# A change to a kernel

A Trainium2 kernel in raw Bass. Each change is traced through the code before it is run; then its result is given, and at the end why.

## The inputs

From the reference program:

~~~python
D_MODEL = 1024
BATCH = 1
SEQ = 256
DEPTH = 2
DEC_BATCH = 1
DEC_SEQ = 256
PAST_LEN = 128
GRID_W = 64
N_MIXERS = 2
N_RWKV = (DEPTH + 1) // 2
N_ATTN = DEPTH // 2
RW_HEAD = 64
RW_HEADS = D_MODEL // RW_HEAD
LORA_W = 64
LORA_A = 64
LORA_V = 32
LORA_G = 128
GN_EPS = 64e-5
AT_HEAD = 128
AT_QH = D_MODEL // AT_HEAD
AT_KVH = 2
AT_GROUP = AT_QH // AT_KVH
Q_BLOCK = 128
ROPE_THETA = 10000.0
D_FF = 2816
NORM_EPS = 1e-6
F32 = jnp.float32
kernel_name = 'hybrid_rwkv7_axial_gqa_encoder'
_drawn_inputs = setup_inputs
def setup_inputs(seed: int = 0) -> dict:
    key = jax.random.key(seed)
    ks = iter(jax.random.split(key, 48))
    D, F, H, N = D_MODEL, D_FF, RW_HEADS, RW_HEAD
    NR, NA = N_RWKV, N_ATTN
    def nrm(shape, scale):
        return jax.random.normal(next(ks), shape, F32) * scale
    def uni(shape, lo, hi):
        return jax.random.uniform(next(ks), shape, F32, lo, hi)
    qkv_w = (AT_QH + 2 * AT_KVH) * AT_HEAD
    return {
        'x_prompt': nrm((BATCH, SEQ, D), 1.0),
        'x_sample': nrm((DEC_BATCH, DEC_SEQ, D), 1.0),
        'c_prompt': nrm((BATCH, D), 1.0),
        'c_sample': nrm((DEC_BATCH, D), 1.0),
        'ada_w': nrm((DEPTH, D, 6 * D), 0.5 * D ** -0.5),
        'ada_b': nrm((DEPTH, 6 * D), 0.02),
        'norm_g': 1.0 + nrm((DEPTH, 4, D), 0.02),
        'rw_mu': uni((NR, 6, D), 0.0, 1.0),
        'rw_rkv': nrm((NR, 3, D, D), D ** -0.5),
        'rw_w0': uni((NR, 2, D), -6.0, -1.0),
        'rw_wA': nrm((NR, 2, D, LORA_W), D ** -0.5),
        'rw_wB': nrm((NR, 2, LORA_W, D), 0.1 * LORA_W ** -0.5),
        'rw_a0': nrm((NR, 2, D), 0.1),
        'rw_aA': nrm((NR, 2, D, LORA_A), D ** -0.5),
        'rw_aB': nrm((NR, 2, LORA_A, D), 0.1 * LORA_A ** -0.5),
        'rw_gA': nrm((NR, D, LORA_G), D ** -0.5),
        'rw_gB': nrm((NR, LORA_G, D), LORA_G ** -0.5),
        'rw_kk': 0.85 + nrm((NR, D), 0.02),
        'rw_ka': 1.0 + nrm((NR, D), 0.02),
        'rw_rk': nrm((NR, H, N), 0.1),
        'rw_lnx': jnp.stack([1.0 + nrm((NR, D), 0.02), nrm((NR, D), 0.02)], axis=1),
        'rw_o': nrm((NR, D, D), D ** -0.5),
        'rw_v0': nrm((NR - 1, D), 0.1),
        'rw_vA': nrm((NR - 1, D, LORA_V), D ** -0.5),
        'rw_vB': nrm((NR - 1, LORA_V, D), LORA_V ** -0.5),
        'at_qkv': nrm((NA, D, qkv_w), D ** -0.5),
        'at_qk_g': 1.0 + nrm((NA, 2, AT_HEAD), 0.02),
        'at_o': nrm((NA, D, D), D ** -0.5),
        'ffn_up': nrm((DEPTH, D, 2 * F), D ** -0.5),
        'ffn_conv_w': nrm((DEPTH, 3, F), 3 ** -0.5),
        'ffn_conv_b': nrm((DEPTH, F), 0.02),
        'ffn_down': nrm((DEPTH, F, D), F ** -0.5),
    }
def setup_inputs(seed=0):
    import zlib
    import numpy as np
    out = dict(_drawn_inputs(seed))
    spreads = {}
    factors = {'norm_g': 2.855,
     'rw_wA': 38.657,
     'rw_wB': 37.186,
     'rw_a0': 4.645,
     'rw_aA': 4.864,
     'rw_aB': 4.948,
     'rw_kk': 38.84,
     'rw_ka': 4.883,
     'at_qk_g': 8.0,
     'ffn_conv_b': 7.969}
    for name, (base, spread) in spreads.items():
        noise = np.random.default_rng([zlib.crc32(name.encode()), seed]).standard_normal(out[name].shape)
        drawn = base * np.exp(spread * noise) if base else spread * noise
        out[name] = __import__('jax').numpy.asarray(drawn.astype(out[name].dtype))
    for name, factor in factors.items():
        out[name] = (out[name] * factor).astype(out[name].dtype)
    return out
~~~

## The kernel

This version passes the check below. Parts that the changes do not touch are left out, as marked.

~~~python
from contextlib import ExitStack
import numpy as np
import concourse.bass as bass
from concourse import mybir
F32 = mybir.dt.float32
F32R = mybir.dt.float32r
ALU = mybir.AluOpType
ACT = mybir.ActivationFunctionType
AX_X = mybir.AxisListType.X
P = 128
D = 1024
KT = D // P
NSEQ = 2
SEQ = 256
TOK = NSEQ * SEQ
# ... lines 16 to 19 left out
NDIR = 2
C = 64
NCH = TOK // C
CPS = SEQ // C
LEVELS = 5
# ... lines 25 to 35 left out
C_QKG = C_PAIR + KT * NPP
# ... lines 37 to 39 left out
K_BLK = K_ONES + P
K_ID = K_BLK + P
K_GM = K_ID + P
K_NT = K_GM + NDIR * P
K_M1 = K_NT + NDIR * C
K_LV = K_M1 + NDIR * C
K_RES = K_LV + NDIR * LEVELS * C
K_COS = K_RES + TOK
# ... lines 48 to 54 stand in the diff
    t = np.zeros((P, NCONST), np.float32)
    t[:, K_ONES:K_ONES + P] = 1.0 / D
    head = np.arange(P) // HEAD
    t[:, K_BLK:K_BLK + P] = (head[:, None] == head[None, :]) / HEAD
    t[:, K_ID:K_ID + P] = np.eye(P)
    i = np.arange(C)
    for n in range(NDIR):
        before = (i[:, None] < i[None, :]) if n == 0 else (i[:, None] > i[None, :])
        upto = before | (i[:, None] == i[None, :])
        gm = np.concatenate([before, upto], 1)
        t[:, K_GM + n * P:K_GM + (n + 1) * P] = np.concatenate([gm, gm], 0)
        t[:, K_NT + n * C:K_NT + (n + 1) * C] = np.tile(before.T, (2, 1))
        same = lambda b: (i[:, None] // b) == (i[None, :] // b)
        t[:, K_M1 + n * C:K_M1 + (n + 1) * C] = np.tile((before.T & same(2)) | np.eye(C, dtype=bool), (2, 1))
        for l in range(LEVELS):
            b = 2 ** (l + 1)
            m = (before & same(2 * b) & ~same(b)) | np.eye(C, dtype=bool)
            o = K_LV + (n * LEVELS + l) * C
            t[:, o:o + C] = np.tile(m, (2, 1))
    t[:, K_RES:K_RES + TOK] = (np.arange(TOK) % C != 0)
    tok = np.arange(SEQ)
    npair = AH // 4
    inv = ROPE_THETA ** (-np.arange(npair, dtype=np.float32) / npair)
    ang = np.concatenate([(tok // GRID_W)[:, None] * inv, (tok % GRID_W)[:, None] * inv], -1).astype(np.float32)
    t[:, K_COS:K_COS + SEQ] = np.tile(np.cos(ang).T, (2, 1))
    t[:, K_SIN:K_SIN + SEQ] = np.concatenate([np.sin(ang).T, -np.sin(ang).T], 0)
    t[:, K_EPS] = NORM_EPS
# ... lines 82 to 87 stand in the diff
    ctx = ExitStack()
    ADA = 3
# ... lines 90 to 93 left out
    with ctx:
        sb = lambda name, shape: ctx.enter_context(nc.sbuf_tensor(name, shape, F32))
        sem = lambda name: ctx.enter_context(nc.semaphore(name))
        x_res = sb("x_res", [P, KT, TOK])
        pt = sb("pt", [P, NPARAM])
        ct = sb("ct", [P, NCONST])
# ... lines 100 to 105 left out
        sx = sb("sx", [P, 2, NDIR, NSEQ, P])
# ... lines 107 to 140 left out
        ps = ctx.enter_context(nc.psum_tensor("ps", [P, 8, 512], F32))
        xr, xk, xv = (big[:, n * KT * TOK:(n + 1) * KT * TOK].rearrange("p (k t) -> p k t", k=KT) for n in range(3))
        mix_out = xr
        h_in = h_pad[:, :, :, 1:SEQ + 1]
        off = [0]
# ... lines 146 to 168 stand in the diff
        t_a1, t_b1, s_exc, s_inc, t_bonn, t_bon = (tile(ring[:, 1, :], n) for n in range(6))
        kbn = xt[:, 0:2048].rearrange("p (n c s) -> p n c s", n=NDIR, c=NCH)
        arn = xt[:, 2048:4096].rearrange("p (n c s) -> p n c s", n=NDIR, c=NCH)
# ... lines 172 to 175 left out
        sq2 = (gm_flat[:, 0:TOK], gm_flat[:, TOK:2 * TOK])
        NTMP = 4
# ... lines 178 to 184 stand in the diff
        att_hi = ff_hi[:, 0:KT, :]
        FU = NSEQ * (SEQ + 2)
# ... lines 187 to 189 left out
        out_sum = sx[:, 0, :, :, :].rearrange("p n q i -> p (n q i)")
# ... lines 191 to 209 left out
        ident = ct[:, K_ID:K_ID + P]
# ... lines 211 to 217 left out
        chunks = lambda ap: ap.rearrange("p (c t) -> p c t", c=NCH)
        pc = lambda n: pcur[:, n:n + 1]
        halves = ((0, C), (C, P))
# ... lines 221 to 226 left out
        pe_tick, act_tick, dve_tick, pool_tick = sem("pe_tick"), sem("act_tick"), sem("dve_tick"), sem("pool_tick")
# ... lines 228 to 254 left out
        sys, sys_in, gram, gram_in = sem("sys"), sem("sys_in"), sem("gram"), sem("gram_in")
        tr, tr_in, ident_in = sem("tr"), sem("tr_in"), sem("ident_in")
        xmm, xev, mmm, mev = (pair_of(n) for n in ("xmm", "xev", "mmm", "mev"))
        tmm, tev, fmm, fev = (pair_of(n) for n in ("tmm", "tev", "fmm", "fev"))
        x0_mm, x0_ev, u_mm, u_ev = (pair_of(n) for n in ("x0_mm", "x0_ev", "u_mm", "u_ev"))
        s_mm, s_ev = pair_of("s_mm"), pair_of("s_ev")
        y_mm, y_cp, y_in = sem("y_mm"), sem("y_cp"), sem("y_in")
# ... lines 262 to 278 left out
            def wait(self, n=None):
                if self.n:
                    self.eng.wait_ge(self.own, self.n if n is None else n)
# ... lines 282 to 377 left out
        def _(pe):
            mm, tp = nc.tensor.matmul, nc.tensor.transpose
# ... lines 380 to 485 left out
            def pair(p, before, after):
                a, b = p + 1, p - 1
                w = ring[:, 0, :]
                def next_keys(k):
                    if k == 0:
                        pe.wait_ge(pair_in, 16 * a + 16)
                        later(bon_in, 2 * a)
                    last = mm(ps[:, 7, :], w[:, D + k * P:D + (k + 1) * P], xk[:, k], start=(k == 0), stop=(k == KT - 1))
                    if k == KT - 1:
                        last.then_inc(projected, 1)
                def next_key_squares():
                    pe.wait_ge(evac, 8 * a + 2)
                    mm(ps[:, 7, :], blk, t_sq, start=True, stop=True).then_inc(head_sum, 1)
                def next_lora(f, n):
                    lo, hi = halves[n]
# ... lines 501 to 531 left out
                def next_bonus():
                    pe.wait_ge(evac, 8 * a + 7)
                    pe.wait_ge(bon_in, 2 * a + 1)
                    mm(ps[:, 7, :], blk, t_sq, start=True, stop=True).then_inc(head_sum, 1)
                def group_norm(step):
                    if step == 0:
                        later(norm_root, p + 1)
                        mm(ps[:, 6, :], blk, o_res[:, b, :], start=True, stop=True).then_inc(mean_mm, 1)
                    elif step == 1:
                        pe.wait_ge(dev_sq, b + 1)
                        mm(ps[:, 6, :], blk, c_sq, start=True, stop=True).then_inc(var_mm, 1)
                    else:
                        if after:
                            pe.wait_ge(evac, 8 * a + 4)
# ... lines 546 to 553 stand in the diff
                        for lo, hi in halves:
# ... lines 555 to 610 stand in the diff
                        next_inputs(l)
                    if l == 2 and before:
                        group_norm(2)
                    for n in range(NDIR):
# ... lines 615 to 683 stand in the diff
            def first_inputs():
                w = ring[:, 0, :]
                pe.wait_ge(pair_in, 16)
                def wide(bank, n, src):
                    return product(ps[:, bank, :], w[:, n * D:(n + 1) * D], src)
                def second(bank, f, n):
                    lo, hi = halves[n]
                    mm(ps[:, bank, :], w[lo:hi, (24 + f) * P:(25 + f) * P], lora[lo:hi, f, :],
# ... lines 692 to 697 left out
                mm(ps[:, 6, :], blk, t_sq, start=True, stop=True).then_inc(head_sum, 1)
# ... lines 699 to 702 left out
                mm(ps[:, 7, :], blk, t_sq, start=True, stop=True).then_inc(head_sum, 1)
# ... lines 704 to 709 left out
            mm(ps[:, 6, :], blk, o_res[:, KT - 1, :], start=True, stop=True).then_inc(mean_mm, 1)
            pe.wait_ge(dev_sq, KT)
            mm(ps[:, 2, :], blk, c_sq, start=True, stop=True).then_inc(var_mm, 1)
            pe.wait_ge(gated, KT - 1)
            pe.wait_ge(gate_in, 16 * KT)
            mm(ps[:, 7, :], gbt[:], lora[:, 2, :], start=True, stop=True).then_inc(gate_mm, 1)
# ... lines 716 to 721 left out
            pe.sem_inc(a_pv, 1)
            for m, bank in enumerate((0, 1, 6, 7)):
                piece(w.n + m, m % 2, ps[:, bank, :], att_hi, h_lo, KT, fresh=(m == 0))
                if m >= KVH:
                    pe.wait_ge(a_ev, m - KVH + 1)
                    mm(ps[:, 2 + m - KVH, :], ones, asq[m - KVH], start=True, stop=True).then_inc(a_ss, 1)
# ... lines 728 to 735 left out
            def query_squares(h, s):
                pe.wait_ge(a_ev, KVH + h + 1)
                pe.wait_ge(a_rt, h + KVH - 1)
                mm(ps[:, 2 + s, :], ones, asq[s], start=True, stop=True).then_inc(a_ss, 1)
# ... lines 740 to 789 left out
        def _(act):
            A = nc.scalar.activation
            norms = [0]
            gq, gk = pt[:, C_QKG:C_QKG + 1], pt[:, C_QKG + 1:C_QKG + 2]
# ... lines 794 to 844 left out
            def mlp(l, last_mlp):
                def late_columns(i, s):
                    m = TOK // P
                    act.wait_ge(late_cols[s], i + 1)
                    A(mod[:, bass.ds(m * (ADA_COLS + s) + 2 * m * i, m), :],
                      ps[:, 6 + s, 0:2 * m].rearrange("p (m q) -> p m q", m=m), ACT.Copy).then_inc(late_taken[s], 1)
                def up_round(i, cols, late=False):
                    for s in range(2):
# ... lines 853 to 864 left out
                        for x in range(2):
                            if late and s == 0:
                                act.wait_ge(late_done[x], i + 1)
                                A(late_rows[x], ps[:, 6 + x, :], ACT.Copy).then_inc(late_row[x], 1)
                            elif late:
                                late_columns(i, x)
                def down_round(i, ahead):
                    for s in range(2):
                        for h in range(2):
                            n = w.n + NRAW * i + 2 * s + h
                            used(n)
                            if h == 1:
                                output_squares(2 * i + s, s, ps[:, 4 + s, :])
                                A(o_res[:, bass.ds(2 * i + s, 1), :], ps[:, 4 + s:5 + s, :], ACT.Copy).then_inc(copied, 1)
# ... lines 879 to 894 left out
            def ada(i):
                def columns_out(n):
                    act.wait_ge(ada_cols, ADA * i + n + 1)
                    m = TOK // P
                    A(mod[:, bass.ds(ADA * m * i + m * n, m), :], ps[:, 4 + n, 0:2 * m].rearrange("p (m q) -> p m q", m=m),
                      ACT.Copy).then_inc(ada_taken, 1)
                for n in range(ADA):
                    act.wait_ge(ada_done[n], i + 1)
                    A(ada_rows[n], ps[:, n, :], ACT.Copy).then_inc(ada_row, 1)
# ... lines 904 to 915 left out
            A(lora[:, 0, :], ps[:, 1, :], ACT.Tanh)
# ... lines 917 to 923 stand in the diff
                    act.wait_ge(projected, 6 * a + count)
                    A(dst, ps[:, bank, :], ACT.Sigmoid, bias=pc(col)).then_inc(evac, 1)
                if step == 0:
# ... lines 927 to 930 left out
                    A(t_k, ps[:, bk, :], ACT.Copy).then_inc(evac, 1)
# ... lines 932 to 941 left out
                elif step == 5:
                    act.wait_ge(projected, 6 * a + 5)
                    A(t_r, ps[:, br, :], ACT.Copy).then_inc(evac, 1)
                    sigmoid(6, s_w[1], bw1, 1)
                elif step == 6:
                    act.wait_ge(pair_used, a + 1)
                    A(t_v, ps[:, bv, :], ACT.Copy).then_inc(evac, 1)
                else:
# ... lines 950 to 953 left out
                    act.wait_ge(expd, 6 * a + 3 * n + 2)
# ... lines 955 to 966 stand in the diff
                    A(c_sq, o_res[:, b, :], ACT.Square).then_inc(dev_sq, 1)
# ... lines 968 to 981 stand in the diff
                    if after:
# ... lines 983 to 999 stand in the diff
                        next_inputs(a, 6)
                    if after and j == 3:
                        next_inputs(a, 8)
                act.wait_ge(y_mm, 2 * CPS * (p + 1))
                act.sem_inc(act_tick, 1)
                A(o_res[:, p, :], ps[:, 0, :], ACT.Copy).then_inc(y_cp, 1)
# ... lines 1006 to 1015 left out
            A(c_b_last, ps[:, 2, :], ACT.Sqrt, bias=ct[:, K_EPS + 1:K_EPS + 2]).then_inc(var_root, 1)
# ... lines 1017 to 1031 left out
            for g in range(KVH):
                used(w.n + KVH + g)
                high(w.n + 2 * KVH + g, g, w.slot[g] + 1)
                A(qh[g], ps[:, 6 + g, :], ACT.Copy).then_inc(v_tr, 1)
            w.add(2 * KVH)
            def root_of(n, s):
                act.wait_ge(a_ss, n + 1)
                act.wait_ge(a_q, n - 1)
                A(ars[s], ps[:, 2 + s, :], ACT.Sqrt, scale=float(D // AH), bias=ct[:, K_EPS:K_EPS + 1]).then_inc(a_rt, 1)
# ... lines 1041 to 1046 left out
            for x in range(KVH):
                act.wait_ge(a_ss, x + 1)
                A(ars[x], ps[:, 2 + x, :], ACT.Sqrt, scale=float(D // AH), bias=ct[:, K_EPS:K_EPS + 1]).then_inc(a_rt, 1)
            for s in range(2):
                query(s, s, 1)
                act.wait_ge(a_tr, s + 1)
                A(vh[:, s, :, :], ps[:, 4 + s, :].rearrange("p (b d) -> p b d", b=4), ACT.Copy).then_inc(v_in, 1)
# ... lines 1054 to 1090 left out
        def _(dve):
# ... lines 1092 to 1192 left out
            for s in range(2):
                dve.sem_inc(taken[s], 1)
            dve.sem_inc(copied, NRAW)
            dve.sem_inc(ada_taken, ADA)
            for s in range(2):
                dve.sem_inc(late_taken[s], 1)
            dve.sem_inc(out_sq_added, 2)
            dve.sem_inc(a_o, 2)
# ... lines 1201 to 1211 left out
            for k in range(KT):
# ... lines 1213 to 1218 left out
                for n, dst in ((0, xr), (2, xk), (3, xv)):
                    own(V.scalar_tensor_tensor(seqs(dst[:, k, :]), seqs(x_res[:, k, :]), mu(n, k), h_in[:, k],
# ... lines 1221 to 1228 left out
                                           ALU.add).then_inc(mixed, 1)
                    n_ring += 1
# ... lines 1231 to 1237 stand in the diff
                V.tensor_copy(pcur[:, NPP:NPP + 2], derived[:, bass.ds(a, 1), :].squeeze(1)).then_inc(pcols, 1)
                dve.wait_ge(pcols, a + 1)
# ... lines 1240 to 1258 left out
            def bonus(a, step):
# ... lines 1260 to 1263 left out
                else:
# ... lines 1265 to 1268 left out
                    V.scalar_tensor_tensor(t_bonn, ps[:, 7, :], float(HEAD), t_v, ALU.mult, ALU.mult).then_inc(bon_in, 1)
# ... lines 1270 to 1285 left out
            def last_products(a):
# ... lines 1287 to 1289 left out
                V.tensor_tensor(arn[:, 1, :, C:P], chunks(t_r), chunks(s_inc), ALU.mult).then_inc(prep, 1)
            def centre(b, bank):
                dve.wait_ge(mean_mm, b + 1)
                V.tensor_tensor(o_res[:, b, :], o_res[:, b, :], ps[:, bank, :], ALU.subtract).then_inc(centred, 1)
# ... lines 1294 to 1311 left out
            def pair(p, before, after):
                a, b = p + 1, p - 1
# ... lines 1314 to 1329 stand in the diff
                    pair_columns(a)
                for l in range(LEVELS):
                    for n in range(NDIR):
                        dve.wait_ge(xmm[n], LEVELS * p + l + 1)
# ... lines 1334 to 1343 stand in the diff
                        finish(b, 1)
# ... lines 1345 to 1347 left out
                        rates(a)
# ... lines 1349 to 1376 stand in the diff
                        elif j == 1:
# ... lines 1378 to 1386 left out
            dve.sem_inc(gate_mm, 1)
# ... lines 1388 to 1424 left out
            def normalise(x, dst, n):
# ... lines 1426 to 1428 left out
                V.tensor_tensor(dst, rot[x], ars[x], ALU.mult).then_inc(a_q, 1)
# ... lines 1430 to 1475 left out
        def _(pool):
            own = Own(pool, pool_own)
            G = nc.gpsimd
# ... lines 1479 to 1484 left out
            def high_input(hi):
                for k in range(0, KT, 2):
                    pool.wait_ge(scaled_used, norms[0] * KT + k + 1)
                    G.tensor_copy(seqs(hi[:, k, :]), h_in[:, k]).then_inc(h_high, 1)
# ... lines 1489 to 1511 left out
            def post_norm(src):
# ... lines 1513 to 1515 left out
                for k in range(KT):
# ... lines 1517 to 1520 left out
                    G.tensor_tensor(tmp4[k % NTMP], src[:, k, :], rs, ALU.mult).then_inc(out_scaled, 1)
                norms[0] += 1
            G.memset(sx[:], 0.0)
            G.memset(h_pad[:, :, :, 0:1], 0.0)
# ... lines 1525 to 1533 stand in the diff
                own.wait()
                own(G.tensor_tensor(t_a[1], t_a[1], t_k, ALU.mult))
                own.wait()
                G.tensor_tensor(t_sq, t_a[0], t_a[1], ALU.add).then_inc(kd_sum, 1)
                pool.wait_ge(kd_sum, a + 1)
                pool.wait_ge(scanned, a + 1)
                G.tensor_tensor(s_exc, s_inc, s_w[0], ALU.subtract).then_inc(cum, 1)
                pool.wait_ge(cum, 2 * a + 1)
            def products(a, n):
# ... lines 1543 to 1545 left out
                own(G.tensor_tensor(kbn[:, n, :, 0:C], chunks(t_a[n]), chunks(s_e2), ALU.mult))
# ... lines 1547 to 1553 left out
            def carry(p, first=False):
# ... lines 1555 to 1557 left out
                pool.sem_inc(pool_tick, 1)
                own(G.tensor_copy(pend[:], pendn[:]))
                own.wait()
                G.tensor_copy(ar, arn).then_inc(carried, 1)
            def keep_bonus(p):
                pool.wait_ge(bon_in, 2 * p + 2)
                pool.sem_inc(pool_tick, 1)
                G.tensor_copy(t_bon, t_bonn).then_inc(bon_copied, 1)
            def pair(p, before, after):
                a = p + 1
                carry(p, not before)
# ... lines 1569 to 1581 stand in the diff
                keep_bonus(p)
                pool.wait_ge(bon_copied, p + 1)
                if after:
                    next_keys(a)
                    products(a, 0)
                    products(a, 1)
            next_keys(0)
# ... lines 1589 to 1673 left out
~~~

## The check

Each version is built for the chip and then run in the instruction-level simulator with its race detector on. The run must end, and the outputs must be finite and agree with the reference within bounds. A version can fail by a data race, a semaphore race, a deadlock, NaN or inf, wrong values, a read of memory that it has not written, or a refusal by the build. The simulator fills memory that was never written with NaN and refuses most reads of bytes that still belong to an earlier tile.

## Change 1, to the kernel above

~~~diff
--- before.py
+++ after.py
@@ -48,7 +48,8 @@
 K_SIN = K_COS + SEQ
 K_EPS = K_SIN + SEQ
 K_SEL = K_EPS + 2
-NCONST = K_SEL + NSEQ
+K_EYE = K_SEL + NSEQ
+NCONST = K_EYE + C
 CG = 32
 NCG = P // CG
 def constants():
@@ -82,6 +83,7 @@
     t[:, K_EPS + 1] = GN_EPS
     for q in range(NSEQ):
         t[q::CG, K_SEL + q] = 1.0
+    t[:, K_EYE:K_EYE + C] = np.tile(np.eye(C), (2, 1))
     return t
 def encoder_trunk(nc, xT, cT, params, consts, ada_w, lora_a, pair_w, gate_w, rw_o, at_kv, at_q, at_o,
                   ffn_up, ffn_down, yT):
@@ -146,23 +148,26 @@
         def part(n):
             off[0] += n
             return scan[:, off[0] - n:off[0]]
-        kb = part(2048).rearrange("p (n c s) -> p n c s", n=NDIR, c=NCH)
+        kb_flat = part(2048)
+        kb = kb_flat.rearrange("p (n f c s) -> p n f c s", n=NDIR, f=2, c=NCH)
         ar = part(2048).rearrange("p (n c s) -> p n c s", n=NDIR, c=NCH)
         gm_flat = part(4096)
-        gm = gm_flat.rearrange("p (n h c s) -> p n h c s", n=NDIR, h=2, c=NCH)
-        wv = part(1024).rearrange("p (c i) -> p c i", c=NCH)
-        nt = part(2048).rearrange("p (n c s) -> p n c s", n=NDIR, c=NCH)
-        mt = part(2048).rearrange("p (n c s) -> p n c s", n=NDIR, c=NCH)
+        gk = gm_flat[:, 0:2048].rearrange("p (n c s) -> p n c s", n=NDIR, c=NCH)
+        gb = gm_flat[:, 2048:3072].rearrange("p (n c s) -> p n c s", n=NDIR, c=NCH)
+        vt = gm_flat[:, 3072:3584].rearrange("p (c i) -> p c i", c=NCH)
+        ut = part(1024).rearrange("p (n c i) -> p n c i", n=NDIR, c=NCH)
+        nt = part(2048)[:, 0:1024].rearrange("p (n c s) -> p n c s", n=NDIR, c=NCH)
+        mt = part(2048)[:, 0:1024].rearrange("p (n c s) -> p n c s", n=NDIR, c=NCH)
         mc_flat = part(1024)
         mc = mc_flat.rearrange("p (n c s) -> p n c s", n=NDIR, c=NCH)
         xc_flat = part(1024)
         xc = xc_flat.rearrange("p (n c s) -> p n c s", n=NDIR, c=NCH)
-        x0s = xc_flat[0:C, 0:2 * NSEQ * P].rearrange("p (n q i) -> p n q i", n=NDIR, q=NSEQ)
+        x0s = xc_flat[:, 0:2 * NSEQ * C].rearrange("p (n q i) -> p n q i", n=NDIR, q=NSEQ)
         stmp = mc_flat[:, 0:2 * NSEQ * C].rearrange("p (n q i) -> p n q i", n=NDIR, q=NSEQ)
         ht = h_pad[:, :, :, :].rearrange("p k q t -> p (k q t)")
         xt = x_res[:, :, :].rearrange("p k t -> p (k t)")
         tile = lambda area, n: area[:, n * TOK:(n + 1) * TOK]
-        mf = ht[0:C, 0:4 * TOK].rearrange("p (n c h t) -> p n c h t", n=NDIR, c=NCH, h=2)
+        mf = ht[:, 0:2 * TOK].rearrange("p (n c t) -> p n c t", n=NDIR, c=NCH)
         c_sq, c_b = tile(ht, 0), tile(ht, 1)
         c_b_last = tile(xt, 0)
         t_r, t_v, t_nkk, s_e2 = (tile(ht, n) for n in range(4, 8))
@@ -178,7 +183,7 @@
         tmp4 = tuple(gm_flat[:, n * TOK:(n + 1) * TOK] for n in (2, 3, 5, 7))
         rs = gm_flat[:, 4 * TOK:5 * TOK]
         hsum = gm_flat[:, 6 * TOK:7 * TOK]
-        mixb = kb.rearrange("p n c s -> p (n c s)")
+        mixb = kb_flat
         mix4 = tuple(mixb[:, n * TOK:(n + 1) * TOK] for n in range(4))
         arf = ar.rearrange("p n c s -> p (n c s)")
         h_lo = h_lo_pad[:, :, :, 1:SEQ + 1]
@@ -546,8 +551,6 @@
                         pe.wait_ge(gate_in, 16 * b + 16)
                         mm(ps[:, 7, :], gbt[:], lora[:, 2, :], start=True, stop=True).then_inc(gate_mm, 1)
                 pe.wait_ge(prep, 2 * p + 2)
-                if before:
-                    pe.wait_ge(s_ev[0], (CPS - 1) * p)
                 pe.sem_inc(pe_tick, 1)
                 for n in range(NDIR):
                     for c in range(NCH):
@@ -555,56 +558,59 @@
                             last = mm(ps[lo:hi, 2 + n, c * C:(c + 1) * C], arn[lo:hi, n, c, 0:C], kbn[lo:hi, n, c, C:P],
                                       start=True, stop=True)
                     last.then_inc(sys, 1)
-                for g in range(8):
-                    n, h, q = g // 4, (g // 2) % 2, g % 2
+                for g in range(6):
                     bank = (4, 5, 0, 1)[g % 4]
                     if g == 2 and before:
                         pe.wait_ge(y_in, b + 1)
                     if g >= 4:
-                        pe.wait_ge(gram_in, 8 * p + g - 3)
-                    lo, hi = halves[h]
-                    for c in range(4):
-                        last = mm(ps[:, bank, c * P:(c + 1) * P], kbn[lo:hi, n, 4 * q + c, :], arn[lo:hi, n, 4 * q + c, :],
-                                  start=True, stop=True)
+                        pe.wait_ge(gram_in, 6 * p + g - 3)
+                    pe.sem_inc(pe_tick, 1)
+                    for c in range(NCH if g >= 4 else 4):
+                        for lo, hi in halves:
+                            if g < 4:
+                                n, cc = g // 2, 4 * (g % 2) + c
+                                last = mm(ps[lo:hi, bank, c * P:(c + 1) * P], kbn[lo:hi, n, cc, 0:C], arn[lo:hi, n, cc, :],
+                                          start=True, stop=True)
+                            else:
+                                n = g - 4
+                                last = mm(ps[lo:hi, bank, c * C:(c + 1) * C], kbn[lo:hi, n, c, C:P], arn[lo:hi, n, c, C:P],
+                                          start=True, stop=True)
                     last.then_inc(gram, 1)
                     if after:
-                        next_keys(g)
+                        for k in ((0,), (1,), (2,), (3,), (4, 5), (6, 7))[g]:
+                            next_keys(k)
                 if before:
                     group_norm(0)
-                for g in range(6):
-                    bank = (4, 5, 0, 1)[g % 4]
+                for g in range(5):
+                    bank = (0, 1, 4, 5)[g % 4]
                     if g < 4:
-                        pe.wait_ge(gram_in, 8 * p + 5 + g)
+                        pe.wait_ge(gram_in, 6 * p + 3 + g)
                     else:
-                        pe.wait_ge(tr_in, 6 * p + g - 3)
-                        pe.sem_inc(pe_tick, 1)
-                    for c in range(4):
-                        if g < 4:
-                            last = tp(ps[:, bank, c * P:(c + 1) * P], kbn[:, g // 2, 4 * (g % 2) + c, :], ident)
-                        else:
-                            cc = 4 * (g - 4) + c
-                            last = tp(ps[0:C, bank, c * P:(c + 1) * P], t_v[:, cc * C:(cc + 1) * C], ident)
+                        pe.wait_ge(tr_in, 5 * p + 1)
+                    pe.sem_inc(pe_tick, 1)
+                    for c in range(NCH):
+                        for lo, hi in halves:
+                            src = kbn[lo:hi, g // 2, c, (g % 2) * C:(g % 2 + 1) * C] if g < 4 else t_v[lo:hi, c * C:(c + 1) * C]
+                            last = mm(ps[lo:hi, bank, c * C:(c + 1) * C], src, ident[lo:hi, lo:hi], start=True, stop=True)
                     last.then_inc(tr, 1)
-                pe.wait_ge(tr_in, 6 * p + 6)
                 for n in range(NDIR):
                     pe.wait_ge(ident_in, 2 * p + n + 1)
+                    pe.sem_inc(pe_tick, 1)
                     for c in range(NCH):
-                        last = tp(ps[:, 2 * n + c // 4, (c % 4) * P:(c % 4 + 1) * P], mt[:, n, c, :], ident)
-                    last.then_inc(tmm[n], 1)
+                        for lo, hi in halves:
+                            last = mm(ps[lo:hi, 2 + n, c * C:(c + 1) * C], mt[lo:hi, n, c, :], ident[lo:hi, lo:hi],
+                                      start=True, stop=True)
+                    last.then_inc(mmm[n], 1)
+                pe.wait_ge(tr_in, 5 * p + 5)
                 for l in range(LEVELS):
                     for n in range(NDIR):
                         pe.wait_ge(mev[n], LEVELS * p + l + 1)
                         pe.sem_inc(pe_tick, 1)
                         for c in range(NCH):
                             for lo, hi in halves:
-                                last = mm(ps[lo:hi, 4 + n, c * C:(c + 1) * C], nt[lo:hi, n, c, lo:hi], mc[lo:hi, n, c, :],
+                                last = mm(ps[lo:hi, 4 + n, c * C:(c + 1) * C], nt[lo:hi, n, c, :], mc[lo:hi, n, c, :],
                                           start=True, stop=True)
                         last.then_inc(xmm[n], 1)
-                    if l > 0:
-                        for n in range(NDIR):
-                            for c in range(NCH):
-                                last = tp(ps[0:C, 2 * n + c // 4, (c % 4) * P:(c % 4 + 1) * P], mc[:, n, c, :], ident)
-                            last.then_inc(tmm[n], 1)
                     if l == 1 and before:
                         group_norm(1)
                     if after:
@@ -615,69 +621,105 @@
                         if l > 0:
                             pe.wait_ge(tev[n], (LEVELS - 1) * p + l)
                         pe.wait_ge(xev[n], LEVELS * p + l + 1)
+                        pe.sem_inc(pe_tick, 1)
+                        for c in range(NCH):
+                            for lo, hi in halves:
+                                last = mm(ps[lo:hi, 4 + n, c * C:(c + 1) * C], mt[lo:hi, n, c, :], xc[lo:hi, n, c, :],
+                                          start=True, stop=True)
+                        last.then_inc(mmm[n] if l < LEVELS - 1 else fmm[n], 1)
                         if l < LEVELS - 1:
-                            pe.sem_inc(pe_tick, 1)
                             for c in range(NCH):
                                 for lo, hi in halves:
-                                    last = mm(ps[lo:hi, 4 + n, c * C:(c + 1) * C], mt[lo:hi, n, c, lo:hi],
-                                              xc[lo:hi, n, c, :], start=True, stop=True)
-                            last.then_inc(mmm[n], 1)
-                        else:
-                            pe.sem_inc(pe_tick, 1)
-                            for c in range(NCH):
-                                for h, (lo, hi) in enumerate(halves):
-                                    last = mm(ps[0:C, 2 * n + h, c * C:(c + 1) * C], mt[lo:hi, n, c, lo:hi], xc[lo:hi, n, c, :],
+                                    last = mm(ps[lo:hi, 2 + n, c * C:(c + 1) * C], xc[lo:hi, n, c, :], mt[lo:hi, n, c, :],
                                               start=True, stop=True)
-                            last.then_inc(fmm[n], 1)
+                            last.then_inc(tmm[n], 1)
+                chunk = lambda n, q, j: q * CPS + (j if n == 0 else CPS - 1 - j)
+                state = lambda n, q, j, lo, hi: sx[lo:hi, j % 2, n, q, 0:C]
+                def from_values(n, j):
+                    for q in range(NSEQ):
+                        c = chunk(n, q, j)
+                        for lo, hi in halves:
+                            last = mm(ps[lo:hi, 2 + n, q * C:(q + 1) * C], gk[lo:hi, n, c, 0:C], vt[lo:hi, c, :],
+                                      start=(j == 0 and q == 0), stop=(j == 0), skip_group_check=True)
+                    if j == 0:
+                        last.then_inc(x0_mm[n], 1)
+                def from_state(n, j):
+                    for q in range(NSEQ):
+                        for lo, hi in halves:
+                            last = mm(ps[lo:hi, 2 + n, q * C:(q + 1) * C], ar[lo:hi, n, chunk(n, q, j), 0:C],
+                                      state(n, q, j, lo, hi), start=False, stop=True, skip_group_check=True)
+                    last.then_inc(x0_mm[n], 1)
+                def solved(n, j):
+                    pe.wait_ge(x0_ev[n], CPS * p + j + 1)
+                    pe.sem_inc(pe_tick, 1)
+                    for q in range(NSEQ):
+                        for lo, hi in halves:
+                            last = mm(ps[lo:hi, 4 + n, q * C:(q + 1) * C], mf[lo:hi, n, chunk(n, q, j), :],
+                                      x0s[lo:hi, n, q, :], start=True, stop=True)
+                    last.then_inc(u_mm[n], 1)
+                def state_keys(n, j):
+                    for q in range(NSEQ):
+                        c = chunk(n, q, j)
+                        for lo, hi in halves:
+                            mm(ps[lo:hi, 2 + n, 256 + q * C:256 + (q + 1) * C], kb[lo:hi, n, 0, c, :], vt[lo:hi, c, :],
+                               start=(q == 0), stop=False, skip_group_check=True)
+                def state_solved(n, j):
+                    for q in range(NSEQ):
+                        c = chunk(n, q, j)
+                        for lo, hi in halves:
+                            last = mm(ps[lo:hi, 2 + n, 256 + q * C:256 + (q + 1) * C], kb[lo:hi, n, 1, c, :],
+                                      ut[lo:hi, n, c, :], start=False, stop=True, skip_group_check=True)
+                    last.then_inc(s_mm[n], 1)
+                def output_known(n, j):
+                    for q in range(NSEQ):
+                        c = chunk(n, q, j)
+                        o = slice(c * C, (c + 1) * C)
+                        for lo, hi in halves:
+                            if j > 0:
+                                mm(ps[lo:hi, n, o], state(n, q, j, lo, hi), ar[lo:hi, n, c, C:P], start=(q == 0), stop=False,
+                                   skip_group_check=True)
+                            mm(ps[lo:hi, n, o], vt[lo:hi, c, :], gk[lo:hi, n, c, C:P], start=(j == 0 and q == 0), stop=False,
+                               skip_group_check=True)
+                def output_solved(n, j):
+                    for q in range(NSEQ):
+                        c = chunk(n, q, j)
+                        for lo, hi in halves:
+                            last = mm(ps[lo:hi, n, c * C:(c + 1) * C], ut[lo:hi, n, c, :], gb[lo:hi, n, c, :], start=False,
+                                      stop=True, skip_group_check=True)
+                    last.then_inc(y_mm, 1)
                 pe.wait_ge(carried, p + 1)
+                pe.sem_inc(pe_tick, 1)
                 for j in range(CPS):
-                    cs = [[q * CPS + (j if n == 0 else CPS - 1 - j) for q in range(NSEQ)] for n in range(NDIR)]
-                    st = sx[:, j % 2]
                     for n in range(NDIR):
                         if j == 0:
-                            pe.wait_ge(fev[n], p + 1)
+                            from_values(n, j)
                         else:
                             pe.wait_ge(s_ev[n], (CPS - 1) * p + j)
-                        pe.sem_inc(pe_tick, 1)
-                        for q in range(NSEQ):
-                            c, o = cs[n][q], q * P
-                            if j > 0:
-                                mm(ps[0:C, 4 + n, o:o + P], ar[:, n, c, 0:C], st[:, n, q, :], start=True, stop=False)
-                            for h in range(2):
-                                last = mm(ps[0:C, 4 + n, o + h * C:o + (h + 1) * C], gm[0:C, n, h, c, 0:C],
-                                          wv[0:C, c, h * C:(h + 1) * C], start=(j == 0), stop=(j == 0 or h == 1))
-                        last.then_inc(x0_mm[n], 1)
+                            pe.sem_inc(pe_tick, 1)
+                            from_state(n, j)
                     if j == 0 and after:
                         next_wide(2, xv, range(4, 8))
                     for n in range(NDIR):
-                        pe.wait_ge(x0_ev[n], CPS * p + j + 1)
-                        pe.sem_inc(pe_tick, 1)
-                        for q in range(NSEQ):
-                            for h in range(2):
-                                o = 256 + q * P + h * C
-                                last = mm(ps[C:P, 4 + n, o:o + C], mf[:, n, cs[n][q], h, :],
-                                          x0s[:, n, q, h * C:(h + 1) * C], start=True, stop=True)
-                        last.then_inc(u_mm[n], 1)
+                        output_known(n, j)
+                    if j == 0:
+                        for n in range(NDIR):
+                            pe.wait_ge(fev[n], p + 1)
+                    for n in range(NDIR):
+                        solved(n, j)
                     if j == 1 and after:
                         next_bonus()
                     if j < CPS - 1:
                         for n in range(NDIR):
-                            pe.wait_ge(u_ev[n], CPS * p + j + 1)
-                            for q in range(NSEQ):
-                                last = mm(ps[:, 4 + n, q * P:(q + 1) * P], kb[:, n, cs[n][q], :], wv[:, cs[n][q], :],
-                                          start=True, stop=True)
-                            last.then_inc(s_mm[n], 1)
+                            state_keys(n, j)
+                        for n in range(NDIR):
+                            from_values(n, j + 1)
                     for n in range(NDIR):
-                        if j == CPS - 1:
-                            pe.wait_ge(u_ev[n], CPS * p + j + 1)
-                        for q in range(NSEQ):
-                            c = cs[n][q]
-                            if j > 0:
-                                mm(ps[:, n, c * C:(c + 1) * C], st[:, n, q, :], ar[:, n, c, C:P], start=True, stop=False)
-                            for h, (lo, hi) in enumerate(halves):
-                                last = mm(ps[lo:hi, n, c * C:(c + 1) * C], wv[:, c, lo:hi], gm[:, n, h, c, C:P],
-                                          start=(j == 0), stop=True)
-                        last.then_inc(y_mm, 1)
+                        pe.wait_ge(u_ev[n], CPS * p + j + 1)
+                        pe.sem_inc(pe_tick, 1)
+                        if j < CPS - 1:
+                            state_solved(n, j)
+                    for n in range(NDIR):
+                        output_solved(n, j)
             def later(s, v):
                 if not isinstance(v, int) or v > 0:
                     pe.wait_ge(s, v)
@@ -917,7 +959,6 @@
             A(lora[:, 1, :], ps[:, 2, :], ACT.Copy)
             A(lora[:, 2, :], ps[:, 3, :], ACT.Sigmoid)
             barrier(act)
-            pairs = [ps[:, 2 * n:2 * n + 2, :].rearrange("p b (c s) -> p (b c) s", s=P) for n in range(NDIR)]
             def next_inputs(a, step, banks=(7, 6, 6, 7, 7, 7, 7, 7)):
                 bk, br, bv, bw0, bw1, ba0, ba1, bn = banks
                 def sigmoid(count, dst, bank, col):
@@ -955,12 +996,9 @@
                     A(s_inc, s_inc, ACT.Exp, scale=-DECAY).then_inc(expd, 1)
             def pair(p, before, after):
                 a, b = p + 1, p - 1
-                for g in range(6):
-                    act.wait_ge(tr, 6 * p + g + 1)
-                    bank = (4, 5, 0, 1)[g % 4]
-                    dst = kb[:, g // 2, 4 * (g % 2):4 * (g % 2) + 4, :] if g < 4 else wv[0:C, 4 * (g - 4):4 * (g - 3), :]
-                    src = ps[:, bank, :] if g < 4 else ps[0:C, bank, :]
-                    A(dst, src.rearrange("p (c s) -> p c s", c=4), ACT.Copy).then_inc(tr_in, 1)
+                for g in range(5):
+                    act.wait_ge(tr, 5 * p + g + 1)
+                    A(kb[:, g // 2, g % 2] if g < 4 else vt, chunks(ps[:, (0, 1, 4, 5)[g % 4], :]), ACT.Copy).then_inc(tr_in, 1)
                 if before:
                     act.wait_ge(centred, b + 1)
                     act.sem_inc(act_tick, 1)
@@ -968,14 +1006,9 @@
                 if after:
                     next_inputs(a, 0)
                 for n in range(NDIR):
-                    act.wait_ge(tmm[n], LEVELS * p + 1)
-                    A(mc[0:C, n, :, :], pairs[n][0:C, :, 0:C], ACT.Copy)
-                    A(mc[C:P, n, :, :], pairs[n][C:P, :, C:P], ACT.Copy).then_inc(mev[n], 1)
+                    act.wait_ge(mmm[n], LEVELS * p + 1)
+                    A(mc[:, n, :, :], chunks(ps[:, 2 + n, :]), ACT.Copy).then_inc(mev[n], 1)
                 for l in range(LEVELS):
-                    if l > 0:
-                        act.wait_ge(tmm[0], LEVELS * p + l + 1)
-                        A(mt[0:C, 0, :, 0:C], pairs[0][0:C, :, 0:C], ACT.Copy)
-                        A(mt[C:P, 0, :, C:P], pairs[0][0:C, :, C:P], ACT.Copy).then_inc(tev[0], 1)
                     if l == 1 and before:
                         act.wait_ge(var_mm, b + 1)
                         A(c_b, ps[:, 6, :], ACT.Sqrt, bias=ct[:, K_EPS + 1:K_EPS + 2]).then_inc(var_root, 1)
@@ -983,17 +1016,17 @@
                         next_inputs(a, l + 1)
                     if l < LEVELS - 1:
                         for n in range(NDIR):
-                            act.wait_ge(mmm[n], (LEVELS - 1) * p + l + 1)
+                            act.wait_ge(mmm[n], LEVELS * p + l + 2)
                             A(mc[:, n, :, :], chunks(ps[:, 4 + n, :]), ACT.Copy).then_inc(mev[n], 1)
+                        act.wait_ge(tmm[0], (LEVELS - 1) * p + l + 1)
+                        A(mt[:, 0, :, :], chunks(ps[:, 2, :]), ACT.Copy).then_inc(tev[0], 1)
                 for n in range(NDIR):
                     act.wait_ge(fmm[n], p + 1)
-                    for h in range(2):
-                        last = A(mf[:, n, :, h, :], chunks(ps[0:C, 2 * n + h, :]), ACT.Copy)
-                    last.then_inc(fev[n], 1)
+                    A(mf[:, n, :, :], chunks(ps[:, 4 + n, :]), ACT.Copy).then_inc(fev[n], 1)
                 for j in range(CPS):
                     for n in range(NDIR):
                         act.wait_ge(x0_mm[n], CPS * p + j + 1)
-                        A(x0s[:, n, :, :], ps[0:C, 4 + n, 0:2 * P].rearrange("p (q i) -> p q i", q=NSEQ),
+                        A(x0s[:, n, :, :], ps[:, 2 + n, 0:2 * C].rearrange("p (q i) -> p q i", q=NSEQ),
                           ACT.Copy).then_inc(x0_ev[n], 1)
                     if after and j == 1:
                         next_inputs(a, 7)
@@ -1231,7 +1264,6 @@
             biases(ADA_FIRST * ADA * TOK // P, 6 * KT)
             own.wait()
             barrier(dve)
-            pairs = [ps[:, 2 * n:2 * n + 2, :].rearrange("p b (c s) -> p (b c) s", s=P) for n in range(NDIR)]
             res = ct[:, K_RES:K_RES + TOK]
             def pair_columns(a):
                 own(V.tensor_copy(pcur[:, 0:NPP], pt[:, bass.ds(C_PAIR + NPP * a, NPP)]))
@@ -1314,16 +1346,18 @@
                 for n in range(NDIR):
                     dve.wait_ge(sys, 2 * p + n + 1)
                     msk = ct[:, K_NT + n * C:K_NT + (n + 1) * C].unsqueeze(1).broadcast_to([P, NCH, C])
-                    for h, (lo, hi) in enumerate(halves):
-                        last = V.tensor_tensor(nt[lo:hi, n, :, lo:hi], chunks(ps[lo:hi, 2 + n, :]), msk[lo:hi], ALU.mult)
-                    last.then_inc(sys_in, 1)
-                for g in range(8):
-                    dve.wait_ge(gram, 8 * p + g + 1)
-                    n, h, q = g // 4, (g // 2) % 2, g % 2
+                    V.tensor_tensor(nt[:, n, :, :], chunks(ps[:, 2 + n, :]), msk, ALU.mult).then_inc(sys_in, 1)
+                for g in range(6):
+                    dve.wait_ge(gram, 6 * p + g + 1)
+                    n, q = (g // 2, g % 2) if g < 4 else (g - 4, 0)
                     bank = (4, 5, 0, 1)[g % 4]
-                    msk = ct[:, K_GM + n * P:K_GM + (n + 1) * P].unsqueeze(1).broadcast_to([P, 4, P])
-                    V.tensor_tensor(gm[:, n, h, 4 * q:4 * q + 4, :], ps[:, bank, :].rearrange("p (c s) -> p c s", c=4), msk,
-                                    ALU.mult).then_inc(gram_in, 1)
+                    if g < 4:
+                        msk = ct[:, K_GM + n * P:K_GM + (n + 1) * P].unsqueeze(1).broadcast_to([P, 4, P])
+                        V.tensor_tensor(gk[:, n, 4 * q:4 * q + 4, :], ps[:, bank, :].rearrange("p (c s) -> p c s", c=4), msk,
+                                        ALU.mult).then_inc(gram_in, 1)
+                    else:
+                        msk = ct[:, K_GM + n * P + C:K_GM + (n + 1) * P].unsqueeze(1).broadcast_to([P, NCH, C])
+                        V.tensor_tensor(gb[:, n, :, :], chunks(ps[:, bank, :]), msk, ALU.mult).then_inc(gram_in, 1)
                 if before:
                     centre(b, 6)
                 if after:
@@ -1334,10 +1368,9 @@
                         o = K_LV + (n * LEVELS + l) * C
                         msk = ct[:, o:o + C].unsqueeze(1).broadcast_to([P, NCH, C])
                         V.tensor_tensor(xc[:, n, :, :], chunks(ps[:, 4 + n, :]), msk, ALU.mult).then_inc(xev[n], 1)
-                    if l > 0:
-                        dve.wait_ge(tmm[1], LEVELS * p + l + 1)
-                        V.tensor_copy(mt[0:C, 1, :, 0:C], pairs[1][0:C, :, 0:C])
-                        V.tensor_copy(mt[C:P, 1, :, C:P], pairs[1][0:C, :, C:P]).then_inc(tev[1], 1)
+                    if l < LEVELS - 1:
+                        dve.wait_ge(tmm[1], (LEVELS - 1) * p + l + 1)
+                        V.tensor_copy(mt[:, 1, :, :], chunks(ps[:, 3, :])).then_inc(tev[1], 1)
                     if before and l == 1:
                         finish(b, 0)
                     if before and l == 2:
@@ -1349,28 +1382,23 @@
                     if after and l == 4:
                         decays(a)
                 pend4 = pend[:, :, :].rearrange("p n (q c) -> p n q c", q=NSEQ)
-                wv4 = wv.rearrange("p (q c) i -> p q c i", q=NSEQ)
+                ut4 = ut.rearrange("p n (q c) i -> p n q c i", q=NSEQ)
                 for j in range(CPS):
                     for n in range(NDIR):
                         dve.wait_ge(u_mm[n], CPS * p + j + 1)
                         c = j if n == 0 else CPS - 1 - j
-                        V.tensor_copy(wv4[C:P, :, c, :], ps[C:P, 4 + n, 256:512].rearrange("p (q i) -> p q i", q=NSEQ)).then_inc(u_ev[n], 1)
+                        V.tensor_copy(ut4[:, n, :, c, :], ps[:, 4 + n, 0:2 * C].rearrange("p (q i) -> p q i", q=NSEQ)).then_inc(u_ev[n], 1)
                     if j < CPS - 1:
                         for n in range(NDIR):
                             c = j if n == 0 else CPS - 1 - j
                             dve.wait_ge(s_mm[n], (CPS - 1) * p + j + 1)
-                            for h, (lo, hi) in enumerate(halves):
-                                sm = ps[lo:hi, 4 + n, 0:2 * P].rearrange("p (q i) -> p q i", q=NSEQ)[:, :, lo:hi]
-                                if j > 0:
-                                    own(V.tensor_tensor(stmp[lo:hi, n, :, :], sm, sx[lo:hi, j % 2, n, :, lo:hi], ALU.add))
+                            src = ps[:, 2 + n, 256:256 + 2 * C].rearrange("p (q i) -> p q i", q=NSEQ)
                             if j > 0:
+                                own(V.tensor_tensor(stmp[:, n, :, :], src, sx[:, j % 2, n, :, 0:C], ALU.add))
                                 own.wait()
-                            for h, (lo, hi) in enumerate(halves):
-                                sm = ps[lo:hi, 4 + n, 0:2 * P].rearrange("p (q i) -> p q i", q=NSEQ)[:, :, lo:hi]
-                                src = stmp[lo:hi, n, :, :] if j > 0 else sm
-                                last = V.tensor_tensor(sx[lo:hi, (j + 1) % 2, n, :, lo:hi], src,
-                                                       pend4[lo:hi, n, :, c:c + 1].broadcast_to([C, NSEQ, C]), ALU.mult)
-                            last.then_inc(s_ev[n], 1)
+                                src = stmp[:, n, :, :]
+                            V.tensor_tensor(sx[:, (j + 1) % 2, n, :, 0:C], src, pend4[:, n, :, c:c + 1].broadcast_to([P, NSEQ, C]),
+                                            ALU.mult).then_inc(s_ev[n], 1)
                     if after:
                         if j == 0:
                             bonus(a, 0)
@@ -1525,9 +1553,6 @@
             G.memset(h_pad[:, :, :, SEQ + 1:SEQ + 2], 0.0).then_inc(pads_in, 1)
             norms[0] += 1
             barrier(pool)
-            own(G.memset(nt, 0.0))
-            own(G.memset(mt, 0.0))
-            own.wait()
             def next_keys(a):
                 pool.wait_ge(kdf, a + 1)
                 own(G.tensor_tensor(t_a[0], t_a[0], t_k, ALU.mult))
@@ -1569,13 +1594,11 @@
                 pool.wait_ge(carried, p + 1)
                 for n in range(NDIR):
                     pool.wait_ge(sys_in, 2 * p + n + 1)
-                    one = ct[:, K_ID:K_ID + P].unsqueeze(1).broadcast_to([P, NCH, P])
+                    one = ct[:, K_EYE:K_EYE + C].unsqueeze(1).broadcast_to([P, NCH, C])
                     own(G.tensor_tensor(nt[:, n], nt[:, n], one, ALU.add))
                     own.wait()
                     m1 = ct[:, K_M1 + n * C:K_M1 + (n + 1) * C].unsqueeze(1).broadcast_to([P, NCH, C])
-                    own(G.tensor_tensor(mt[0:C, n, :, 0:C], nt[0:C, n, :, 0:C], m1[0:C], ALU.mult))
-                    own.wait()
-                    G.tensor_tensor(mt[C:P, n, :, C:P], nt[C:P, n, :, C:P], m1[C:P], ALU.mult).then_inc(ident_in, 1)
+                    G.tensor_tensor(mt[:, n], nt[:, n], m1, ALU.mult).then_inc(ident_in, 1)
                     pool.wait_ge(ident_in, 2 * p + n + 1)
                 if before:
                     pool.wait_ge(gated, p)
~~~

### Trace

1. The hunks, in order.
- Constants: `K_EYE`, 64 new columns of `ct`.
- Views: `kb` becomes `[n f c s]`; `gm`, `wv` give way to `gk`, `gb`, `vt`, `ut`; `nt`, `mt` use 1024 columns; `x0s`, `mf` span 128 partitions; `mixb = kb_flat`.
- PE: drops `wait_ge(s_ev[0], (CPS - 1) * p)`; six gram groups in banks 4, 5, 0, 1, 4, 5; five identity-matmul groups in banks 0, 1, 4, 5, 0; the `mt` transpose goes to bank 2+n on `mmm`; levels use banks 4+n and 2+n (`tmm`); the scan uses banks n, 2+n, 4+n.
- ACT: `tr` 5 per pair; new evacuations into `mc`, `mt[:, 0]`, `mf`, `x0s`.
- DVE: `nt`, `gk`, `gb`, `mt[:, 1]` after `xev` of the same level, `ut`, state from columns 256:384 of bank 2+n.
- Pool: memsets of `nt`, `mt` removed; `one` from `K_EYE`.

2. Space and first writes. The parts still sum to 2048+2048+4096+1024+2048+2048+1024+1024. `ct` grows 256 bytes per partition; the other allocations are left out, so no total can be formed. Do the removed memsets leave bytes unwritten? DVE writes `nt[:, n, :, :]` whole, and Pool writes `mt[:, n]` whole from it before `ident_in`. `vt`, `ut`, `gb`, `gk` are each written whole or per chunk before their reader. Closed.

3. Semaphore counts, p = 0, 1. `gram` and `gram_in` reach 6 then 12; `tr` and `tr_in` 5 then 10; `mmm[n]` gets 1+4 = 5 = `LEVELS`; `mev[n]` 5; `tmm[n]`, `tev[n]` 4; `x0_mm`, `u_mm` 4; `s_mm` 3; `y_mm` 8 = `2 * CPS`. ACT at l = 3, p = 1 waits `mmm` ≥ 10, which is the last increment. All counts agree.

4. Gram and transposes. Gram g = 4 reuses bank 4 after `gram_in` ≥ 6p+1, g = 5 bank 5 after 6p+2. Transpose g = 0..3 wait 6p+3..6p+6, the readers of banks 0, 1, 4, 5. g = 4 reuses bank 0 after `tr_in` ≥ 5p+1. The `mt` transpose into bank 2+n waits `ident_in`, which follows `sys_in`, so DVE has read that bank. Level 0 writes banks 4, 5 after `tr_in` ≥ 5p+5. Operand and output partitions match (0 or 64), so the two row tiles write different quadrants.

5. Can the levels deadlock? PE issues xmm(l,0), xmm(l,1), then per n mmm and tmm. DVE issues xev(l,0), xev(l,1), then waits `tmm[1]`, which needs only those `xev` and `tev[1]` of l-1. ACT waits mmm0, mmm1, tmm0 in PE's order mmm0, tmm0, mmm1. No cycle appears.

6. Level hazards. tmm(l,n) writes bank 2+n after `tev[n]` ≥ 4p+l, or at l = 0 after `mev[n]` ≥ 5p+1. mmm overwrites bank 4+n after `xev`. The `mt` copies wait `tmm`, whose matmul is the last reader; the Trainium skill, TensorE page, states that matmuls complete in program order. Does DVE's rewrite of `xc[:, 0]` at l+1 overtake tmm(l,0)? It waits `xmm[0]`, a later matmul. Closed.

7. Scan, bank 2+n at j = 0. `from_values(n, 0)` writes it after PE waited `tev[n]` ≥ 4p+4 at l = 4. ACT reads `ps[:, 2 + n, 0:2 * C]` after `x0_mm`; `solved` waits `x0_ev`. Then `state_keys(n, 0)` writes columns 256:384 and `from_values(n, 1)` columns 0:128. `state_solved` increments `s_mm`; DVE reads 256:384; `from_state(n, 1)` waits `s_ev[n]` ≥ 3p+1. For j = 1, 2 `state_keys` follows both that wait and `x0_ev`. No two engines meet in the bank.

8. Written-bits in bank 2+n. The Trainium skill, PSUM page, says a start clears the bits of the whole bank in the written quadrants, and a matmul without it overwrites where clear and adds where set. `state_keys` q = 0 clears; q = 1 overwrites 320:384; `from_values(n, j+1)` has `start=False` and overwrites 0:128; `state_solved` adds on 256:384; `from_state` adds on 0:128. The sums are right for j = 0, 1, 2. At j = 3 no new start is needed.

9. Written-bits in bank n. `output_known` starts at q = 0 each j, clearing bits only, so earlier chunks keep their data. For j = 2, n = 0: chunk 2 start, add; chunk 6 overwrite, add; `output_solved` adds before the next start. Right. Bank 0 and 1 were released by `tr_in` ≥ 5p+5.

10. Bank 4+n in the scan. `solved(n, 0)` follows `fev[n]` ≥ p+1; `solved(n, j+1)` follows `u_ev[n]` ≥ 4p+j+1. Closed.

11. `sx` reuse. DVE at j writes slot (j+1)%2 after `s_mm`; its earlier reader `output_known(n, j-1)` is an earlier matmul. At j = 0 of pair p+1 slot 1 was last read at j = 3 of p, also earlier. `ut` chunk c is per direction and written once per pair.

12. The removed wait on `s_ev[0]`. Formerly banks 4, 5 held the state product; now bank 2+n does, and the sys matmuls of pair p+1 write it. At j = 3 PE waited `s_ev[n]` ≥ 3p+3 and `x0_ev[n]` ≥ 4p+4, covering the last DVE and ACT reads. Banks 4, 5 were released by `u_ev` ≥ 4p+4. Closed.

13. Aliases. `mf` now occupies `ht[:, 0:1024]`, exactly `c_sq` and `c_b`, on all partitions. ACT writes `c_sq` of pair p+1 after waiting `tr`, later than every `solved` of p. ACT writes `mf` after `fmm`, which follows `xev` ≥ 5p+5; DVE issued `finish` at l = 1, 2 before that; its body is left out. `x0s` over `xc` is written after `x0_mm`, later than `fmm`. `stmp` over `mc` is used after `s_mm`, when the last `mc` reader is done. `gk` of p+1 is written after `gram`, later than the outputs of p.

14. Same-engine rewrites. `mc[:, n]` is rewritten by ACT after `mmm`, reached through `mev`, `xmm`, `xev`. ACT's first `mc` write in p+1 against DVE's `stmp` read: `s_ev` ≥ 3p+3, then PE, then `mmm`. `ar` is read after `carried` ≥ p+1.

15. Algebra. With M = `mc`, Mᵀ = `mt`: X = mask(ntᵀ M), new M = mtᵀ X = M X, new Mᵀ = xcᵀ mt = Xᵀ Mᵀ. Consistent. `gk[..., 0:C]` is keys against a, `gk[..., C:P]` keys against r, `gb` b against r with the `upto` mask at `K_GM + n * P + C`. `kb[:, n, 0]` pairs with `vt`, `kb[:, n, 1]` with `ut`, as the old stacked `wv` did. `K_EYE` tiles the identity on both halves.

16. Legality. DVE operations take one PSUM input; `skip_group_check` is a builder argument on which the Trainium skill does not say anything. Pool operands are SBUF.

17. Weighing. No certain fault was found. The riskiest access is the two accumulation groups sharing bank 2+n: `start=(q == 0)` in `state_keys` alone closes the values, and `pe.wait_ge(s_ev[n], (CPS - 1) * p + j)` closes the bank conflict. Remaining risk lies in left-out lines (`finish`, SBUF total) and rounding under the enlarged inputs. The forecast is a pass.

Verdict before the run: it passes the check (chance of passing: 69 in 100).

### Result

The version passed the check. It also gave the right result on a Trainium2 chip.

## Why change 1 passed

A near version failed with a data race:

~~~text
PsumBankConflict: PSUM bank conflict (core 0): DVE READ(ps) and the earlier PE WRITE(ps) both use PSUM bank 4, partitions 0-31, and nothing orders them: the earlier instruction is PE instruction #918 and engine DVE is only synchronized with PE instructions through #911.
Prior Instruction I-1470 :  PE Matmult out=[dt.float32@ps_set+2368:[[4096, 64], [1, 64]]] in=[dt.float32@area_set+19712:[[36096, 64], [1, 64]], dt.float32@area_set+12544:[[36096, 64], [1, 64]]] start_tensor_calc=False stop_tensor_calc=False tile_size=(64, 64) tile_position=(0, 0) 
[cut]
~~~

From that version to this one:

~~~diff
--- before.py
+++ after.py
@@ -641,5 +641,5 @@
                         for lo, hi in halves:
                             last = mm(ps[lo:hi, 2 + n, q * C:(q + 1) * C], gk[lo:hi, n, c, 0:C], vt[lo:hi, c, :],
-                                      start=(q == 0), stop=(j == 0), skip_group_check=True)
+                                      start=(j == 0 and q == 0), stop=(j == 0), skip_group_check=True)
                     if j == 0:
                         last.then_inc(x0_mm[n], 1)
@@ -662,5 +662,5 @@
                         c = chunk(n, q, j)
                         for lo, hi in halves:
-                            mm(ps[lo:hi, 4 + n, 256 + q * C:256 + (q + 1) * C], kb[lo:hi, n, 0, c, :], vt[lo:hi, c, :],
+                            mm(ps[lo:hi, 2 + n, 256 + q * C:256 + (q + 1) * C], kb[lo:hi, n, 0, c, :], vt[lo:hi, c, :],
                                start=(q == 0), stop=False, skip_group_check=True)
                 def state_solved(n, j):
@@ -668,5 +668,5 @@
                         c = chunk(n, q, j)
                         for lo, hi in halves:
-                            last = mm(ps[lo:hi, 4 + n, 256 + q * C:256 + (q + 1) * C], kb[lo:hi, n, 1, c, :],
+                            last = mm(ps[lo:hi, 2 + n, 256 + q * C:256 + (q + 1) * C], kb[lo:hi, n, 1, c, :],
                                       ut[lo:hi, n, c, :], start=False, stop=True, skip_group_check=True)
                     last.then_inc(s_mm[n], 1)
@@ -1393,5 +1393,5 @@
                             c = j if n == 0 else CPS - 1 - j
                             dve.wait_ge(s_mm[n], (CPS - 1) * p + j + 1)
-                            src = ps[:, 4 + n, 256:256 + 2 * C].rearrange("p (q i) -> p q i", q=NSEQ)
+                            src = ps[:, 2 + n, 256:256 + 2 * C].rearrange("p (q i) -> p q i", q=NSEQ)
                             if j > 0:
                                 own(V.tensor_tensor(stmp[:, n, :, :], src, sx[:, j % 2, n, :, 0:C], ALU.add))
~~~

The tightest place is `state_keys(n, j)`, which PE issues after `solved(n, j)` and before `pe.wait_ge(u_ev[n], ...)`. In that window DVE, released by `u_mm[n]`, copies `ps[:, 4 + n, 0:2 * C]` into `ut4`. The Trainium skill, "PSUM — Partial Sum Buffer", states that two engines collide per bank and quadrant even on disjoint columns; the message applies the same rule.

The near version sent `state_keys` to bank `4 + n`. I-1470 writes `ps_set+2368` = 4·512 + 320 with start and stop both False: `state_keys`, n = 0, q = 1, lower half. The DVE read is likely the `ut4` copy, since #911 to #918 spans the four matmuls of `solved(1, j)` and three of `state_keys`.

This version writes `ps[lo:hi, 2 + n, 256 + q * C:...]`. ACT has left that bank by the `x0_ev[n]` wait in `solved`. DVE enters only after `s_mm[n]`, and `from_state` waits for `s_ev[n]`.

Two accumulation groups now share that bank, so `from_values` needs `start=(j == 0 and q == 0)`. By the same page, a start at j > 0 would clear the written-bits of `state_keys`, and `state_solved` would overwrite instead of add (not run).

The trace in hindsight. Steps 7 and 8 decided it: engine order and written-bits in bank 2+n. Step 10 checked only `solved` in bank 4+n and never stated that no matmul writes there during DVE's `ut4` copy, the window that failed in the near version.

Step 5 is false in "needs only those `xev` and `tev[1]` of l-1": for l > 0 PE first waits `tev[0]` ≥ 4p+l at n = 0. No cycle results.

Step 17 credits `s_ev[n]` with closing the bank conflict; `state_keys` also depends on `x0_ev[n]`.

Steps 2 and 13 rested on left-out lines (SBUF total, `finish`), step 16 on unknown `skip_group_check` behaviour. The pass and the chip run settle these and the rounding doubt.

To carry over. When matmuls are issued early to fill a wait, check that no other engine has been released to read the same PSUM bank and quadrant, even at other columns. If they move into a bank holding another open accumulation group, check that only the first matmul issued in each quadrant carries the start flag.
